# A change to a kernel

A Trainium2 kernel in raw Bass for eight cores. Each change is traced through the code before it is run; then its result is given, and at the end why.

## The inputs

From the reference program:

~~~python
D_MODEL = 1024
BATCH = 16
SEQ = 256
DEPTH = 1
DEC_BATCH = 8
DEC_SEQ = 2048
PAST_LEN = 256
GRID_W = 64
HEAD_DIM = 64
NA_HEADS = 8
NA_ROWS = 8
NA_COLS = 16
SWA_HEADS = 8
SWA_KV_HEADS = 2
SWA_GROUPS = SWA_HEADS // SWA_KV_HEADS
SWA_WINDOW = 128
BLOCK = 128
FFN_DIM = 2816
ROPE_BASE = 10000.0
EPS = 1e-6
NEG_INF = -1e30
N_MOD = 9
NA_WIDTH = NA_HEADS * HEAD_DIM
SWA_Q_WIDTH = SWA_HEADS * HEAD_DIM
SWA_KV_WIDTH = SWA_KV_HEADS * HEAD_DIM
IN_SPLITS = (NA_WIDTH, 2 * NA_WIDTH, 3 * NA_WIDTH,
             3 * NA_WIDTH + SWA_Q_WIDTH,
             3 * NA_WIDTH + SWA_Q_WIDTH + SWA_KV_WIDTH,
             3 * NA_WIDTH + SWA_Q_WIDTH + 2 * SWA_KV_WIDTH)
IN_COLS = IN_SPLITS[-1] + 2 * D_MODEL
def setup_inputs(seed: int = 0) -> dict:
    key = jax.random.key(seed)
    ks = jax.random.split(key, 32)
    nrm = lambda k, shape, s: jax.random.normal(k, shape, jnp.float32) * s
    D, F = D_MODEL, FFN_DIM
    return {
        "x_prompt": nrm(ks[0], (BATCH, SEQ, D), 1.0),
        "x_sample": nrm(ks[1], (DEC_BATCH, DEC_SEQ, D), 1.0),
        "cache_na_k": nrm(ks[2], (DEC_BATCH, DEPTH, PAST_LEN, NA_HEADS, HEAD_DIM), 1.0),
        "cache_na_v": nrm(ks[3], (DEC_BATCH, DEPTH, PAST_LEN, NA_HEADS, HEAD_DIM), 1.0),
        "cache_swa_k": nrm(ks[4], (DEC_BATCH, DEPTH, PAST_LEN, SWA_KV_HEADS, HEAD_DIM), 1.0),
        "cache_swa_v": nrm(ks[5], (DEC_BATCH, DEPTH, PAST_LEN, SWA_KV_HEADS, HEAD_DIM), 1.0),
        "c": nrm(ks[6], (DEC_BATCH, D), 1.0),
        "c_ctx": nrm(ks[7], (D,), 1.0),
        "w_ada": nrm(ks[8], (DEPTH, D, N_MOD * D), 0.5 * D ** -0.5),
        "b_ada": nrm(ks[9], (DEPTH, N_MOD * D), 0.01),
        "norm_ffn1": 1.0 + nrm(ks[10], (DEPTH, D), 0.01),
        "ffn1_w_gate": nrm(ks[11], (DEPTH, D, F), D ** -0.5),
        "ffn1_w_up": nrm(ks[12], (DEPTH, D, F), D ** -0.5),
        "ffn1_w_down": nrm(ks[13], (DEPTH, F, D), F ** -0.5),
        "norm_mix": 1.0 + nrm(ks[14], (DEPTH, D), 0.01),
        "w_in": nrm(ks[15], (DEPTH, D, IN_COLS), D ** -0.5),
        "na_rel_bias": nrm(ks[16], (DEPTH, NA_HEADS, 2 * NA_ROWS - 1, 2 * NA_COLS - 1), 0.1),
        "swa_sink": nrm(ks[17], (DEPTH, SWA_HEADS), 0.5),
        "w_branch_na": nrm(ks[18], (DEPTH, NA_WIDTH, D), NA_WIDTH ** -0.5),
        "w_branch_swa": nrm(ks[19], (DEPTH, SWA_Q_WIDTH, D), SWA_Q_WIDTH ** -0.5),
        "w_out": nrm(ks[20], (DEPTH, D, D), D ** -0.5),
        "norm_ffn2": 1.0 + nrm(ks[21], (DEPTH, D), 0.01),
        "ffn2_w_gate": nrm(ks[22], (DEPTH, D, F), D ** -0.5),
        "ffn2_w_up": nrm(ks[23], (DEPTH, D, F), D ** -0.5),
        "ffn2_w_down": nrm(ks[24], (DEPTH, F, D), F ** -0.5),
        "norm_final": 1.0 + nrm(ks[25], (D,), 0.01),
    }
~~~

## The kernel

This version passes the check below. Parts that the changes do not touch are left out, as marked.

~~~python
import numpy as np
from contextlib import ExitStack
import concourse.bass as bass
import concourse.mybir as mybir
from concourse.bass_utils import run_bass_kernel_spmd
F32 = mybir.dt.float32
BF16 = mybir.dt.bfloat16
AF = mybir.ActivationFunctionType
ALU = mybir.AluOpType
D = 1024
FF = 2816
NCH = 8
NF = 22
T = 2560
TS = 2048
TILE = 512
NT = 5
EPS = 1e-6
NEG = -30000.0
G = 2
NG = NF // G
# ... lines 22 to 33 left out
        self.b, self.need, self.full, self.done = b, need, full, done
# ... lines 35 to 38 left out
    def take(self, b, readers=1):
# ... lines 40 to 43 left out
    def ring(self, name, ids, readers=1):
        i = self.turn.get(name, 0)
        self.turn[name] = i + 1
        return self.take(ids[i % len(ids)], readers)
class Step:
    def __init__(self, br, c, kind, t, n, **more):
        self.br, self.c, self.kind, self.t, self.n = br, c, kind, t, n
# ... lines 51 to 53 left out
        self.first = self.final = False
# ... lines 55 to 78 left out
def build():
    nc = bass.Bass("TRN2", target_bir_lowering=False)
    def din(name, shape):
        return nc.dram_tensor(name, shape, F32, kind="ExternalInput").ap()
    def dout(name, shape):
        return nc.dram_tensor(name, shape, F32, kind="ExternalOutput").ap()
# ... lines 85 to 87 left out
    f1w = din("f1w", [NG, 128, 6144])
    f2w = din("f2w", [NG, 128, 6144])
    wv_na = din("wv_na", [128, 4096])
    wqk_na = din("wqk_na", [4, 128, 2048])
    wq_sw = din("wq_sw", [128, 4096])
    wk_sw = din("wk_sw", [128, 2048])
    wv_sw = din("wv_sw", [128, 1024])
# ... lines 95 to 97 left out
    ck_na = din("ck_na", [128, 1024])
    ck_sw = din("ck_sw", [128, 512])
    cv_na = din("cv_na", [128, 1024])
    cv_sw = din("cv_sw", [128, 256])
# ... lines 102 to 109 left out
    B = Banks()
    u_ada, u_st, u_pj, gu, dn, u_mg, u_wo = {}, {}, {}, {}, {}, {}, {}
    plan = []
# ... lines 113 to 128 stand in the diff
    for c in range(4):
        stores["kn", c, 4] = len(stores)
# ... lines 131 to 190 stand in the diff
    steps, units, biased, steps_end, ended = [], [], [], {}, []
# ... lines 192 to 195 left out
        before, slots[i] = slots[i], user
# ... lines 197 to 199 left out
        b, before = slot(uses)
        for j, key in enumerate(keys):
# ... lines 202 to 206 left out
    for br in range(2):
# ... lines 208 to 238 left out
        plan.append(("div", ended.pop(0)))
    for dc in range(NCH):
# ... lines 241 to 257 stand in the diff
        return n // 3 if n < 12 else n - 8
    with ExitStack() as st:
        def sem(name):
            return st.enter_context(nc.semaphore(name))
        ps_full = [sem(f"ps_full{i}") for i in range(8)]
# ... lines 263 to 274 stand in the diff
        d_mg = [sem(f"d_mg{i}") for i in range(2)]
        d_kv = [sem(f"d_kv{i}") for i in range(2)]
        d_y = sem("d_y")
        v_set, v_sc, a_sct, a_es = [sem(n) for n in ("v_set", "v_sc", "a_sct", "a_es")]
        d_st = [sem(f"d_st{i}") for i in range(4)]
        sq_full, sq_free = sem("sq_full"), sem("sq_free")
        rs_exp, tm_full, h_done, fin_norm = sem("rs_exp"), sem("tm_full"), sem("h_done"), sem("fin_norm")
# ... lines 282 to 288 stand in the diff
        sizes = {F32: 4, BF16: 2}
        BASE = 16512
        at = [BASE]
        def put(name, shape, dt, offset=None):
            size = sizes[dt] * int(np.prod(shape[1:]))
            if offset is None:
                offset = at[0]
                at[0] += -(-size // 32) * 32
            assert offset + size <= 229344, (name, offset + size)
            return nc.alloc_sbuf_tensor_at(name, shape, dt, offset=offset)
        hT = put("hT", [128, NCH, T], BF16)
        W0 = at[0]
        wslot = [put(f"wslot{i}", [128, 6144], BF16) for i in range(2)]
        ones_b = put("ones_b", [128, 128], BF16)
        one64 = put("one64", [128, 64], BF16)
        scal = put("scal", [128, 3, 3, NCH, 2], F32)
        prm = put("prm", [128, 124], F32)
        modT = put("modT", [128, 72, 2], F32)
        scT = put("scT", [128, NCH, 2], BF16)
# ... lines 308 to 313 stand in the diff
        gains = prm[:, 72:96].rearrange("p (i c) -> p i c", i=3)
# ... lines 315 to 317 left out
        xT = put("xT", [128, NT, NCH, TILE], F32, R0)
# ... lines 319 to 326 stand in the diff
        w_g = [put(f"w_g{i}", [128, 3072], BF16, W0 + (18432, 0)[i]) for i in range(2)]
        yT = put("yT", [128, NCH, T], BF16, R0)
        bias = [put(f"bias{i}", [128, 2, BIAS_N], BF16, R0 + (40960, 25600)[i]) for i in range(2)]
        qn = [put(f"qn{i}", [128, T], BF16, R0 + (81920, 56320)[i]) for i in range(2)]
        kn = [put(f"kn{i}", [128, T], BF16, R0 + (87040, 61440)[i]) for i in range(2)]
        osb = put("osb", [128, 2, 2, 512], F32, R0 + 66560)
        kvst = [rstd[:, 2, :], put("kvst", [128, 512], F32, R0 + 74752)[:]]
# ... lines 334 to 340 stand in the diff
        cks = put("cks", [128, 2, 256], BF16, R0 + 76800)
        cvs = put("cvs", [128, 2, 128], BF16, R0 + 77824)
        vs = put("vs", [128, 20, 128], BF16, R0 + 40960)
# ... lines 344 to 351 stand in the diff
            return 0 if t < 4 else 1
        def ffn_w(slot):
# ... lines 354 to 369 stand in the diff
            out, off = [], 0
# ... lines 371 to 387 left out
        def pe(e):
# ... lines 389 to 393 left out
            def fill(u, pairs):
                if u.step:
                    step_read(u.step)
                if u.need:
                    e.wait_ge(ps_free[u.b], u.need)
                n = len(pairs)
                for i, (out, lhs, rhs) in enumerate(pairs):
                    mm = e.matmul(out, lhs, rhs, start=(i == 0), stop=(i == n - 1))
                mm.then_inc(ps_full[u.b], 1)
            for p in plan:
# ... lines 404 to 419 left out
                elif what == "st":
# ... lines 421 to 426 left out
                    for c in range(NCH):
                        e.wait_ge(sq_full, (ph * NT + t) * NCH + c + 1)
                        mm = e.matmul(banks[u.b], ones_b[:], sqb[:, c, :], start=(c == 0), stop=(c == 7))
                        mm.then_inc(sq_free if c < 7 else ps_full[u.b], 1)
                elif what in ("gate", "up"):
                    ph, g, t, j = p[1:]
                    u = gu[ph, g, t, j, what]
# ... lines 434 to 440 stand in the diff
                        if g == 0 and j == 0 and what == "gate":
                            e.wait_ge(h_done, (ph * NT + t) * NCH + c + 1)
                        mm = e.matmul(banks[u.b], wv[:, c, j * 128:(j + 1) * 128], hT[:, c, tsl(t)], start=(c == 0),
                                      stop=(c == 7))
                    mm.then_inc(ps_full[u.b], 1)
                elif what == "dn":
# ... lines 447 to 453 stand in the diff
                    if u.need:
# ... lines 455 to 458 left out
                    mm.then_inc(ps_full[u.b], 1)
                elif what == "pj":
                    name, i, t = p[1:]
                    u = u_pj[p[1:]]
                    if name == "vn":
                        if t == 0:
# ... lines 465 to 481 stand in the diff
                        wv = w_qs if name == "qs" else w_ks
                        fill(u, [(banks[u.b], wv[:, k, i * 128:(i + 1) * 128], hT[:, k, tsl(t)]) for k in range(NCH)])
                    else:
                        if t == 0:
                            e.wait_ge(d_wvs, 16)
# ... lines 487 to 587 left out
                elif what == "mg":
# ... lines 589 to 594 left out
                    if dc == 0 and t == 0:
                        e.wait_ge(y_done, len(units))
                    bg1, bg2, bb1, bb2 = u_mg[dc, t]
                    fill(bg1, [(banks[bg1.b], wgv[:, k, 0:128], hT[:, k, tsl(t)]) for k in range(NCH)])
                    fill(bg2, [(banks[bg2.b], wgv[:, k, 128:256], hT[:, k, tsl(t)]) for k in range(NCH)])
# ... lines 600 to 612 stand in the diff
                e.wait_ge(ps_full[u.b], u.full)
                lo = slice(0, 64) if key[0] == "ks" else slice(0, 128)
                if n < 4:
                    if n == 0:
                        for t in (3, 4):
                            e.wait_ge(d_spill[t], 16)
# ... lines 619 to 625 left out
                e.copy(buf[lo, :], banks[u.b][lo, :]).then_inc(ps_free[u.b], 1)
            e.wait_ge(d_prm, 16)
            e.activation(scT[:], condT, AF.Silu).then_inc(a_sct, 1)
# ... lines 629 to 636 stand in the diff
                                e.wait_ge(d_x[t], 16)
# ... lines 638 to 659 left out
                elif what == "nm" and p[1] < 3:
                    ph, t, cs = p[1:]
                    for c in cs:
                        i = (ph * NT + t) * NCH + c
                        e.wait_ge(tm_full, i + 1)
                        e.activation(hT[:, c, tsl(t)], tmpn[:, i % 4, :], AF.Identity,
                                     bias=scal[:, ph, 1, c, kind(t):kind(t) + 1], scale=1.0).then_inc(h_done, 1)
# ... lines 667 to 677 stand in the diff
                    name, i, t = key = p[1:]
# ... lines 679 to 681 left out
                    elif name == "vn" and t % 2 == 1:
                        e.wait_ge(ps_full[u.b], u.full)
# ... lines 684 to 690 stand in the diff
                        old = steps[s.no - 4]
                        if old.final:
                            e.wait_ge(o_full, old.unit + 1)
                        else:
                            e.wait_ge(p_free, old.no - old.unit + 1)
# ... lines 696 to 725 left out
        def dve(e):
# ... lines 727 to 740 left out
            for p in plan:
# ... lines 742 to 764 left out
                elif what == "nm":
# ... lines 766 to 769 left out
                    for c in cs:
# ... lines 771 to 775 left out
                        if i >= 4:
                            e.wait_ge(h_done, i - 3)
                        e.scalar_tensor_tensor(tmpn[:, i % 4, :], xT[:, t, c, :], scal[:, ph, 0, c, kind(t):kind(t) + 1],
# ... lines 779 to 792 stand in the diff
                    ph, g, t, dc = p[1:]
                    u = dn[ph, g, t, dc]
                    e.wait_ge(ps_full[u.b], u.full)
# ... lines 796 to 803 left out
                elif what == "pj":
# ... lines 805 to 813 left out
                    elif name in ("qn", "kn"):
                        if i >= 2 and t == 0:
                            old = steps[steps_end[0, i - 2] - 1]
                            e.wait_ge(o_full, old.unit + 1)
                        if i == 1 and t == 0:
# ... lines 819 to 829 stand in the diff
                    else:
                        dst = qs[i % 2][:, tsl(t)] if name == "qs" else ks[:, i, tsl(t)]
# ... lines 832 to 871 left out
                elif what == "mg":
# ... lines 873 to 879 left out
                    for ug, ub, i in ((bg1, bb1, 0), (bg2, bb2, 2)):
                        e.wait_ge(ps_free[ug.b], ug.done)
                        e.wait_ge(ps_full[ub.b], ub.full)
                        e.tensor_tensor(tmpn[:, i + n % 2, :], banks[ub.b], tmpn[:, i + n % 2, :], ALU.mult
# ... lines 884 to 917 stand in the diff
                if dc >= 2:
# ... lines 919 to 981 stand in the diff
                        if s.c < 2:
# ... lines 983 to 991 left out
                elif what == "pj" and p[1] in ("qs", "ks") and p[3] < 4:
# ... lines 993 to 999 left out
                    e.wait_ge(r_mul, n + 1)
# ... lines 1001 to 1018 stand in the diff
                u = dn[0, NG - 1, t, 7]
                e.wait_ge(ps_free[u.b], u.done)
                e.dma_start(out=scrX[t], in_=xT[:, t].rearrange("p c n -> p (c n)")).then_inc(d_spill[t], 16)
# ... lines 1022 to 1046 left out
            for n in range(len(ropes)):
# ... lines 1048 to 1050 left out
                load = cs_load(n) + 2
                if (n == len(ropes) - 1 or cs_load(n + 1) != cs_load(n)) and load < 16:
# ... lines 1053 to 1059 stand in the diff
                for h in range(2):
                    e.wait_ge(fin_norm, 8 * t + 4 * h + 4)
                    e.dma_start(out=y_fm[t, :, h * 2048:(h + 1) * 2048],
                                in_=xT[:, t, 4 * h:4 * h + 4].rearrange("p c n -> p (c n)")).then_inc(d_y, 16)
# ... lines 1064 to 1068 left out
        with nc.Block() as block:
# ... lines 1070 to 1081 left out
            @block.sync
# ... lines 1083 to 1088 stand in the diff
    col = (tok % 64).astype(np.float32)
    freqs = np.power(np.float32(10000.0), -np.arange(16, dtype=np.float32) / np.float32(16)).astype(np.float32)
    cos = np.zeros((128, TS), np.float32)
    sin = np.zeros((128, TS), np.float32)
    for p in range(128):
        d = p % 64
        pos = row if d < 32 else col
        dd = d % 32
# ... lines 1097 to 1106 stand in the diff
def _bias_index():
    ri, ci = np.arange(128) // 16, np.arange(128) % 16
    dr, dc, ok = [], [], []
# ... lines 1110 to 1125 left out
    return np.concatenate(dr, axis=1), np.concatenate(dc, axis=1), np.concatenate(ok, axis=1)
# ... lines 1127 to 1129 left out
def _prep(x_prompt, x_sample, cache_na_k, cache_na_v, cache_swa_k, cache_swa_v, c, c_ctx,
# ... lines 1131 to 1135 left out
    x_prompt, x_sample = f(x_prompt), f(x_sample)
    def ffn_blocks(wg, wu, wd):
        gate = f(wg)[0].reshape(8, 128, NG, 256).transpose(2, 1, 0, 3).reshape(NG, 128, 2048)
        up = f(wu)[0].reshape(8, 128, NG, 256).transpose(2, 1, 0, 3).reshape(NG, 128, 2048)
        down = f(wd)[0].reshape(NG, 2, 128, D).transpose(0, 2, 1, 3).reshape(NG, 128, 2048)
        return tight(np.concatenate([gate, up, down], axis=2))
# ... lines 1142 to 1149 left out
    for dc in range(NCH):
        cs = slice(dc * 128, (dc + 1) * 128)
        gates = np.concatenate([w[:, 2304:3328][:, cs], w[:, 3328:4352][:, cs]], axis=1)
        branches = np.concatenate([wbn[:, cs], wbs[:, cs]], axis=1)
        mg.append(np.concatenate([rows(gates).reshape(128, 2048), rows(branches, 4).reshape(128, 1024)], axis=1))
# ... lines 1155 to 1172 left out
    cnk, cnv, csk, csv = f(cache_na_k), f(cache_na_v), f(cache_swa_k), f(cache_swa_v)
# ... lines 1174 to 1180 stand in the diff
        m["ck_na"] = tight(cnk[i, 0].reshape(256, 4, 128).transpose(2, 1, 0).reshape(128, 1024))
# ... lines 1182 to 1187 left out
def _run(in_maps):
    if "nc" not in _NC_CACHE:
        _NC_CACHE["nc"] = build()
# ... lines 1191 to 1197 stand in the diff
        "nv_na": [R[i]["nv_na"].reshape(512, 8, 64) for i in range(8)],
# ... lines 1199 to 1206 left out
~~~

## The check

Each version is built for the chip and then run in the instruction-level simulator with its race detector on. The run must end, and the outputs must be finite and agree with the reference within bounds. A version can fail by a data race, a semaphore race, a deadlock, NaN or inf, wrong values, a read of memory that it has not written, or a refusal by the build. The simulator fills memory that was never written with NaN and refuses most reads of bytes that still belong to an earlier tile. The race detector takes semaphore waits and drains, with what follows from them, as order. Queue order serves between TensorE's matmuls and transposes, except in the row-tile case below; on another engine it does not order a compute instruction's write after an earlier compute instruction's read, whatever the distance. It also counts as data races, when nothing orders them, two engines on one PSUM bank and 32-partition quadrant, reads included; two matmuls from different row tiles of one tiling mode into one bank and quadrant; and two Pool instructions in which different Q7 cores both read or both write the same 16 partitions, the cores being counted from each operand's start partition. A wait on an engine's compute instruction covers its earlier compute instructions. Most reads of SBUF or PSUM bytes last written under another tensor's name are refused, padding included.

## Change 1, to the kernel above

~~~diff
--- before.py
+++ after.py
@@ -113,16 +113,34 @@
     def ada(piece):
         u_ada[piece] = B.take(7)
         plan.append(("ada", piece))
+        if piece >= 4 and piece + 3 < 18:
+            plan.append(("ld_ada", piece + 3))
     def norm(n, t):
         u_st[n, t] = B.take(7)
         plan.append(("st", n, t))
     def proj(*key):
         readers = 2 if key in stores else 1
-        u_pj[key] = B.ring("pj", (6, 7), readers)
+        u_pj[key] = B.ring("pj", range(6), readers)
         plan.append(("pj",) + key)
     def down(ph, g, t, dc):
         dn[ph, g, t, dc] = B.ring("dn", (4, 5, 6))
         plan.append(("dn", ph, g, t, dc))
+        if t == 4 and dc == 7 and g + 2 < NG:
+            plan.append(("ld_d", ph, g + 2))
+    def squares(n, t, cs=range(NCH)):
+        plan.append(("sq", n, t, cs))
+    def scale(n, t, cs=range(NCH)):
+        plan.append(("nm", n, t, cs))
+    def out_proj(t, sq=None, nm=None):
+        for dc in range(NCH):
+            u_wo[t, dc] = B.ring("gu", range(4))
+            plan.append(("wo", t, dc))
+            if nm:
+                scale(*nm, range(dc, dc + 1))
+            if sq and dc in (2, 4):
+                squares(*sq, range(2 * dc - 4, 2 * dc))
+        if sq:
+            norm(*sq)
     stores = {}
     for blk in range(16, 20):
         stores["vn", 0, blk] = len(stores)
@@ -131,60 +149,86 @@
     stores["vs", 0, 4] = len(stores)
     for kv in range(2):
         stores["ks", kv, 4] = len(stores)
+    FIRST = [(g, t) for t in range(NT) for g in range(2)]
+    MIDDLE = [(g, t) for g in range(2, NG - 2) for t in range(NT)]
+    LAST = ([(9, 0), (9, 1), (10, 0), (9, 2), (10, 1), (9, 3), (10, 2), (9, 4), (10, 3), (10, 4)],
+            [(9, 0), (9, 1), (10, 0), (10, 1), (9, 2), (10, 2), (9, 3), (10, 3), (9, 4), (10, 4)])
+    SQ = {0: {(0, 1): (0, 2), (0, 2): (0, 3), (0, 3): (0, 4), (9, 2): (1, 0), (9, 3): (1, 1), (9, 4): (1, 2)},
+          2: {(1, 0): (2, 2), (1, 1): (2, 3), (0, 2): (2, 4), (9, 2): (3, 0), (10, 2): (3, 1), (10, 3): (3, 2), (10, 4): (3, 3)}}
+    NM = {0: {(1, 1): (0, 2), (1, 2): (0, 3), (1, 3): (0, 4), (10, 1): (1, 0), (10, 2): (1, 1), (10, 3): (1, 2)},
+          2: {(0, 0): (2, 1), (0, 1): (2, 2), (1, 2): (2, 4), (10, 2): (3, 0), (9, 3): (3, 1), (9, 4): (3, 2)}}
+    fsteps, fno = [], {}
     def feed_forward(ph):
-        pend = None
-        for g in range(NG):
-            for t in range(NT):
-                early = (0, t + 1) if ph == 0 and g == 0 and 1 <= t < 4 else None
-                late = (ph + 1, t - 2) if g == NG - 1 and t >= 2 else None
-                nm = early or late
-                for j in range(G):
-                    for half in range(2):
-                        what = ("gate", "up")[half]
-                        gu[ph, g, t, j, what] = B.ring("gu", range(4))
-                        plan.append((what, ph, g, t, j))
-                        if half == 0 and ph == 0 and g == 0 and t == 1 and j == 0:
-                            ada(4)
-                            ada(5)
-                        if half == 1 and ph == 0 and g > 0 and j == 1 and (t == 1 or (t == 3 and g in (2, 4))):
-                            ada(6 + len([1 for p in u_ada if p >= 6]))
-                        if half == 0 and nm and j == 0:
-                            norm(*nm)
-                        if ph == 2 and g == 0 and t == 0 and j == 1 and half == 0:
-                            norm(2, 4)
-                        if pend is not None:
-                            for dc in range(4 * j + 2 * half, 4 * j + 2 * half + 2):
-                                down(ph, *pend, dc)
-                                if nm and j == 1:
-                                    plan.append(("nm",) + nm + (range(2 * dc - 8, 2 * dc - 6),))
-                if ph == 2 and g == 0 and t == 0:
-                    plan.append(("nm", 2, 4, range(8)))
-                if ph == 0 and g == 0 and t < 3:
-                    plan.append(("sq", 0, t + 2))
-                if g == NG - 1 and 1 <= t:
-                    plan.append(("sq", ph + 1, t - 1))
-                pend = (g, t)
-        norm(ph + 1, 3)
-        for dc in range(8):
-            down(ph, *pend, dc)
-            plan.append(("nm", ph + 1, 3, range(dc, dc + 1)))
-        plan.append(("sq", ph + 1, 4))
-    plan.append(("sq", 0, 0))
+        pend = []
+        for g, t in FIRST + MIDDLE + LAST[ph // 2]:
+            fno[ph, g, t] = len(fsteps)
+            fsteps.append((ph, g, t))
+            first = ph == 0 and g < 2 and t == 0
+            sq, nm = SQ[ph].get((g, t)), NM[ph].get((g, t))
+            todo = []
+            if not first:
+                todo = [(*key, dc) for key in pend for dc in range(NCH)]
+                pend = []
+            if ph == 0 and (g, t) == (0, 1):
+                pend = [todo[8][:2]]
+                todo = todo[:8]
+            if ph == 2 and (g, t) in ((0, 1), (0, 2)):
+                out_proj(t + 2, nm=(2, 3) if t == 2 else None)
+            for q in range(4):
+                j, what = q // 2, ("gate", "up")[q % 2]
+                gu[ph, g, t, j, what] = B.ring("gu", range(4))
+                plan.append((what, ph, g, t, j))
+                if q == 3 and t == 4 and g + 2 < NG:
+                    plan.append(("ld_gu", ph, g + 2))
+                if ph == 0 and (g, t, q) == (0, 1, 0):
+                    for piece in (4, 5):
+                        ada(piece)
+                if ph == 0 and g > 0 and q == 3 and (t == 1 or (t == 3 and g in (2, 4))):
+                    ada(6 + len([1 for p in u_ada if p >= 6]))
+                if sq and q < 2:
+                    squares(*sq, range(4 * q, 4 * q + 4))
+                if sq and q == 3:
+                    norm(*sq)
+                if (ph, g, t) == (0, 1, 0) and q == 1:
+                    norm(0, 1)
+                n = len(todo) // 4
+                for i, (g1, t1, dc) in enumerate(todo[n * q:n * q + n]):
+                    down(ph, g1, t1, dc)
+                    if nm and i < 2:
+                        scale(*nm, range(2 * q + i, 2 * q + i + 1))
+                if nm and not todo:
+                    scale(*nm, range(2 * q, 2 * q + 2))
+                if (ph, g, t) == (0, 1, 0) and q >= 2:
+                    scale(0, 1, range(4 * q - 8, 4 * q - 4))
+            if (ph, g, t) == (0, 0, 0):
+                squares(0, 1)
+            pend.append((g, t))
+        if ph == 0:
+            squares(1, 3)
+        for dc in range(NCH):
+            down(ph, *pend[0], dc)
+            if ph == 2:
+                scale(3, 3, range(dc, dc + 1))
+    for piece in range(4):
+        plan.append(("ld_ada", piece))
+    plan += [("ld_gu", 0, 0), ("ld_gu", 0, 1), ("ld_d", 0, 0), ("ld_ada", 4), ("ld_ada", 5), ("ld_d", 0, 1), ("ld_ada", 6)]
+    squares(0, 0)
     norm(0, 0)
     for piece in range(4):
         ada(piece)
-    plan.append(("nm", 0, 0, range(8)))
-    plan.append(("sq", 0, 1))
-    norm(0, 1)
-    plan.append(("nm", 0, 1, range(8)))
+    scale(0, 0)
     feed_forward(0)
+    plan.append(("mixers",))
     for t in range(NT):
         if t == 1:
+            squares(1, 4)
             norm(1, 4)
         for b in range(4):
             proj("vn", 0, 4 * t + b)
-            if t == 1:
-                plan.append(("nm", 1, 4, range(2 * b, 2 * b + 2)))
+            if t == 0 and b == 1:
+                norm(1, 3)
+            if t < 2 and b >= 2:
+                scale(1, 3 + t, range(4 * b - 8, 4 * b - 4))
         proj("qn", 0, t)
         proj("kn", 0, t)
     before_att = list(B.freed)
@@ -241,17 +285,14 @@
         for t in range(NT):
             u_mg[dc, t] = [B.ring("mg", range(4)) for _ in range(4)]
             plan.append(("mg", dc, t))
-    for t in range(NT):
-        for dc in range(NCH):
-            u_wo[t, dc] = B.ring("wo", range(6))
-        plan.append(("wo", t))
-        plan.append(("sq", 2, t))
-        if t >= 1:
-            norm(2, t - 1)
-            plan.append(("nm", 2, t - 1, range(8)))
+    plan += [("ld_gu", 2, 0), ("ld_gu", 2, 1), ("ld_d", 2, 0), ("ld_d", 2, 1)]
+    out_proj(0)
+    out_proj(1, sq=(2, 0))
+    out_proj(2, sq=(2, 1), nm=(2, 0))
     feed_forward(2)
+    squares(3, 4)
     norm(3, 4)
-    plan.append(("nm", 3, 4, range(8)))
+    scale(3, 4)
     ropes = [(p[1], p[2], p[3]) for p in plan if p[0] == "pj" and p[1] in ("qs", "ks") and p[3] < 4]
     rope_no = {r: i for i, r in enumerate(ropes)}
     def cs_load(n):
@@ -263,12 +304,13 @@
         ps_free = [sem(f"ps_free{i}") for i in range(8)]
         d_prm, d_band = sem("d_prm"), sem("d_band")
         d_x = [sem(f"d_x{i}") for i in range(NT)]
-        d_ada = [sem(f"d_ada{i}") for i in range(3)]
-        d_ws = [sem(f"d_ws{i}") for i in range(2)]
+        d_ada = [sem(f"d_ada{i}") for i in range(4)]
+        d_wg = [sem(f"d_wg{i}") for i in range(2)]
+        d_wd = [sem(f"d_wd{i}") for i in range(2)]
         d_spill = [sem(f"d_spill{i}") for i in range(NT)]
         d_xt2 = [sem(f"d_xt2_{i}") for i in range(NT)]
         d_wvn, d_wqn, d_wsk, d_wvs = [sem(n) for n in ("d_wvn", "d_wks", "d_wqs", "d_wvs")]
-        d_wqk = [sem(f"d_wqk{i}") for i in range(2)]
+        d_wqk = [sem(f"d_wqk{i}") for i in range(4)]
         d_bias = [sem(f"d_bias{i}") for i in range(2)]
         d_ck, d_cv, d_wo = sem("d_ck"), sem("d_cv"), sem("d_wo")
         d_cs = [sem(f"d_cs{i}") for i in range(2)]
@@ -282,7 +324,6 @@
         s_full, l_full, p_full, p_free = sem("s_full"), sem("l_full"), sem("p_full"), sem("p_free")
         o_full, o_ev, o_ln, o_rec, y_done = [sem(n) for n in ("o_full", "o_ev", "o_ln", "o_rec", "y_done")]
         r_dve, r_mul, r_done = sem("r_dve"), sem("r_mul"), sem("r_done")
-        hp_done = sem("hp_done")
         m_done, m_sg = sem("m_done"), sem("m_sg")
         ps = st.enter_context(nc.psum_tensor("ps", [128, 8, 512], F32))
         banks = [ps[:, i, :] for i in range(8)]
@@ -308,6 +349,7 @@
         es = put("es", [128, 4], F32)
         sqb = put("sqb", [128, NCH, 512], BF16)
         rstd = put("rstd", [128, 3, 512], F32)
+        ada3 = put("ada3", [128, 4096], BF16, at[0])
         tmpn = put("tmpn", [128, 4, 512], F32)
         R0 = at[0]
         badaT = prm[:, 0:72]
@@ -319,8 +361,8 @@
         actb = [put(f"actb{i}", [128, 2, 512], BF16, R0 + 81920 + 2048 * i) for i in range(3)]
         sgb = [put(f"sgb{i}", [128, 512], F32, R0 + 88064 + 2048 * i) for i in range(2)]
         adas = [put(f"adas{i}", [128, 4096], BF16, R0 + 92160 + 8192 * i) for i in range(3)]
-        w_vn = put("w_vn", [128, NCH, 512], BF16, W0 + 12288)
-        w_qk = [put(f"w_qk{i}", [128, NCH, 256], BF16, W0 + (20480, 0)[i]) for i in range(2)]
+        w_vn = put("w_vn", [128, NCH, 512], BF16, R0)
+        w_qk = [put(f"w_qk{i}", [128, NCH, 256], BF16, (R0 + 8192, W0, W0 + 20480)[i]) for i in range(3)]
         w_qs = put("w_qs", [128, NCH, 512], BF16, W0 + 4096)
         w_ks = put("w_ks", [128, NCH, 256], BF16, W0 + 12288)
         w_vs = put("w_vs", [128, NCH, 128], BF16, W0 + 16384)
@@ -334,7 +376,6 @@
         vst = [put(f"vst{i}", [128, 512], F32, R0 + 56320 + 2048 * i) for i in range(4)]
         band = put("band", [128, 3, TILE], BF16, R0 + 110592)
         ropet = put("ropet", [128, 4, 512], F32, R0 + 102400)
-        hP = put("hP", [128, 4, NCH, TILE], BF16, R0)
         vn = put("vn", [128, 20, 512], BF16, R0 + 92160)
         cvn = put("cvn", [128, 2, 512], BF16, R0 + 116736)
         ckn = put("ckn", [128, 4, 256], BF16, R0 + 118784)
@@ -344,8 +385,8 @@
         csT = put("csT", [128, 2, 2, TILE], F32, R0 + 81920)
         ks = put("ks", [128, 2, T], BF16, R0 + 92160)
         qs = [put(f"qs{i}", [128, T], BF16, R0 + (56320, 61440)[i]) for i in range(2)]
-        mT = put("mT", [128, NT, NCH, TILE], BF16, R0 + 49152)
-        wo = put("wo", [128, NCH, D], BF16, R0 + 90112)
+        mT = [put(f"mT{t}", [128, NCH, TILE], BF16, R0 + (40960 + 8192 * t if t < 4 else 108544)) for t in range(NT)]
+        wo = put("wo", [128, NCH, D], BF16, R0 + 92160)
         def tsl(t):
             return slice(t * TILE, (t + 1) * TILE)
         def kind(t):
@@ -354,16 +395,15 @@
             w = wslot[slot]
             return (w[:, 0:2048].rearrange("p (c n) -> p c n", c=8), w[:, 2048:4096].rearrange("p (c n) -> p c n", c=8),
                     w[:, 4096:6144].rearrange("p (j n) -> p j n", j=G))
+        def w_qk_of(c):
+            return w_qk[(0, 1, 2, 1)[c]]
         def ada_w(piece):
-            return wslot[1][:, 0:4096] if piece == 3 else adas[(piece - 1) % 3 if piece >= 4 else piece][:]
+            return ada3[:] if piece == 3 else adas[(piece - 1) % 3 if piece >= 4 else piece][:]
         def d_ada_of(piece):
-            return d_ws[1] if piece == 3 else d_ada[(piece - 1) % 3 if piece >= 4 else piece]
+            return d_ada[3] if piece == 3 else d_ada[(piece - 1) % 3 if piece >= 4 else piece]
         ADA_LOADS = {p: 16 if p <= 3 else 16 * ((p - 4) // 3 + 2) for p in range(18)}
-        FFN_LOADS, loads = {}, [0, 16]
-        for ph in (0, 2):
-            for g in range(NG):
-                loads[g % 2] += 16
-                FFN_LOADS[ph, g] = loads[g % 2]
+        def ffn_loads(ph, g):
+            return 16 * (g // 2 + 1 + (0 if ph == 0 else (NG + 1 - g % 2) // 2))
         def grid(ap):
             return ap.rearrange("p (r c) -> p r c", c=64)
         def rects(s):
@@ -434,7 +474,7 @@
                     wgv, wuv, wdv = ffn_w(g % 2)
                     wv = wgv if what == "gate" else wuv
                     if t == 0 and j == 0 and what == "gate":
-                        e.wait_ge(d_ws[g % 2], FFN_LOADS[ph, g])
+                        e.wait_ge(d_wg[g % 2], ffn_loads(ph, g))
                     if u.need:
                         e.wait_ge(ps_free[u.b], u.need)
                     for c in range(NCH):
@@ -447,7 +487,9 @@
                     ph, g, t, dc = p[1:]
                     u = dn[ph, g, t, dc]
                     wdv = ffn_w(g % 2)[2]
-                    k = ((0 if ph == 0 else NG) + g) * NT + t
+                    k = fno[ph, g, t]
+                    if t == 0 and dc == 0:
+                        e.wait_ge(d_wd[g % 2], ffn_loads(ph, g))
                     if dc == 0:
                         u1 = gu[ph, g, t, 1, "up"]
                         e.wait_ge(ps_free[u1.b], u1.done)
@@ -465,17 +507,16 @@
                             e.wait_ge(d_wvn, 16)
                         if t == 16:
                             e.wait_ge(h_done, 2 * NT * NCH)
-                        if t < 16:
-                            e.wait_ge(hp_done, t // 4 + 1)
-                            keys = [hP[:, t // 4, k, 128 * (t % 4):128 * (t % 4) + 128] for k in range(NCH)]
-                        else:
-                            keys = [hT[:, k, t * 128:(t + 1) * 128] for k in range(NCH)]
+                        e.wait_ge(h_done, (NT + t // 4 + 1) * NCH)
+                        at0 = t // 4 * TILE
+                        keys = [hT[:, k, at0 + t % 4:at0 + TILE:4] if t < 16 else hT[:, k, t * 128:(t + 1) * 128]
+                                for k in range(NCH)]
                         fill(u, [(banks[u.b], keys[k], w_vn[:, k, :]) for k in range(NCH)])
                     elif name in ("qn", "kn"):
                         if t == 0:
-                            e.wait_ge(d_wqk[i % 2], 16 * (i // 2 + 1))
+                            e.wait_ge(d_wqk[i], 16)
                         at0 = 0 if name == "qn" else 128
-                        fill(u, [(banks[u.b], w_qk[i % 2][:, k, at0:at0 + 128], hT[:, k, tsl(t)]) for k in range(NCH)])
+                        fill(u, [(banks[u.b], w_qk_of(i)[:, k, at0:at0 + 128], hT[:, k, tsl(t)]) for k in range(NCH)])
                     elif name in ("qs", "ks"):
                         if t == 0 and i == 0:
                             e.wait_ge(d_wqn if name == "ks" else d_wsk, 16)
@@ -600,13 +641,13 @@
                     fill(bb1, [(banks[bb1.b], wbv[:, k, 0:128], yT[:, k, tsl(t)]) for k in range(4)])
                     fill(bb2, [(banks[bb2.b], wbv[:, k, 128:256], yT[:, 4 + k, tsl(t)]) for k in range(4)])
                 elif what == "wo":
-                    t = p[1]
-                    if t == 0:
+                    t, dc = p[1:]
+                    if t == 0 and dc == 0:
                         e.wait_ge(d_wo, 16)
-                    e.wait_ge(m_done, 7 * NT + t + 1)
-                    for dc in range(NCH):
-                        u = u_wo[t, dc]
-                        fill(u, [(banks[u.b], wo[:, k, dc * 128:(dc + 1) * 128], mT[:, t, k, :]) for k in range(NCH)])
+                    if dc == 0:
+                        e.wait_ge(m_done, 7 * NT + t + 1)
+                    u = u_wo[t, dc]
+                    fill(u, [(banks[u.b], wo[:, k, dc * 128:(dc + 1) * 128], mT[t][:, k, :]) for k in range(NCH)])
         def act(e):
             def store(key):
                 u, n = u_pj[key], stores[key]
@@ -629,8 +670,8 @@
             for p in plan:
                 what = p[0]
                 if what == "sq":
-                    ph, t = p[1:]
-                    for c in range(NCH):
+                    ph, t, cs = p[1:]
+                    for c in cs:
                         i = (ph * NT + t) * NCH + c
                         if ph == 0:
                             if c == 0:
@@ -667,11 +708,10 @@
                 elif what == "gate":
                     ph, g, t, j = p[1:]
                     ug = gu[ph, g, t, j, "gate"]
-                    i = 2 * (((0 if ph == 0 else NG) + g) * NT + t) + j
+                    i = 2 * fno[ph, g, t] + j
                     e.wait_ge(ps_full[ug.b], ug.full)
                     if i >= 2:
-                        k = (i - 2) // 2
-                        u = gu[0 if k < NG * NT else 2, k // NT % NG, k % NT, i % 2, "up"]
+                        u = gu[(*fsteps[(i - 2) // 2], j, "up")]
                         e.wait_ge(ps_free[u.b], u.done)
                     e.activation(sgb[i % 2][:], banks[ug.b], AF.Silu).then_inc(ps_free[ug.b], 1)
                 elif what == "pj":
@@ -684,7 +724,11 @@
                         e.copy(vn[:, t, :], banks[u.b]).then_inc(ps_free[u.b], 1)
                     elif name == "qn" and i == 0:
                         e.wait_ge(ps_full[u.b], u.full)
-                        e.copy(qn[0][:, tsl(t)], banks[u.b]).then_inc(ps_free[u.b], 1)
+                        if t == 4:
+                            e.copy(qn[0][:, tsl(t)], banks[u.b]).then_inc(ps_free[u.b], 1)
+                        else:
+                            e.copy(qn[0][:, tsl(t)].rearrange("p (r b c) -> p r c b", r=8, b=4),
+                                   banks[u.b].rearrange("p (r c b) -> p r c b", r=8, b=4)).then_inc(ps_free[u.b], 1)
                 elif what == "S":
                     s = p[1]
                     if s.no >= 4:
@@ -779,14 +823,13 @@
                                                rstd[:, n % 3, :], ALU.mult, ALU.mult).then_inc(tm_full, 1)
                 elif what == "up":
                     ph, g, t, j = p[1:]
-                    k = ((0 if ph == 0 else NG) + g) * NT + t
+                    k = fno[ph, g, t]
                     i = 2 * k + j
                     bg, bu = gu[ph, g, t, j, "gate"], gu[ph, g, t, j, "up"]
                     e.wait_ge(ps_full[bu.b], bu.full)
                     e.wait_ge(ps_free[bg.b], bg.done)
-                    if j == 0 and k >= 3 and (ph == 0 or k >= NG * NT + 3):
-                        old = k - 3 - (0 if ph == 0 else NG * NT)
-                        u = dn[ph, old // NT, old % NT, 7]
+                    if j == 0 and k >= 3 and fsteps[k - 3][0] == ph:
+                        u = dn[(*fsteps[k - 3], 7)]
                         e.wait_ge(ps_full[u.b], u.full)
                     e.tensor_tensor(actb[k % 3][:, j, :], banks[bu.b], sgb[i % 2][:], ALU.mult).then_inc(ps_free[bu.b], 1)
                 elif what == "dn":
@@ -819,11 +862,12 @@
                             for d in d_st:
                                 e.wait_ge(d, 16)
                         dst = (qn if name == "qn" else kn)[i % 2][:, tsl(t)]
-                        if name == "qn" or t == 4:
+                        if t == 4:
                             e.tensor_copy(dst, banks[u.b]).then_inc(ps_free[u.b], 1)
                         else:
-                            e.tensor_copy(dst.rearrange("p (b r c) -> p r b c", b=4, r=8),
-                                          banks[u.b].rearrange("p (r b c) -> p r b c", r=8, b=4)).then_inc(ps_free[u.b], 1)
+                            form = "p (r b c) -> p r c b" if name == "qn" else "p (b r c) -> p r c b"
+                            e.tensor_copy(dst.rearrange(form, b=4, r=8), banks[u.b].rearrange("p (r c b) -> p r c b", r=8, b=4)
+                                          ).then_inc(ps_free[u.b], 1)
                     elif name == "vs":
                         e.tensor_copy(vs[:, 4 * t:4 * t + 4, :].rearrange("p b n -> p (b n)"), banks[u.b]
                                       ).then_inc(ps_free[u.b], 1)
@@ -884,34 +928,32 @@
                                         ).then_inc(ps_free[ub.b], 1)
                     e.wait_ge(ps_free[bb1.b], bb1.done)
                     e.wait_ge(ps_free[bb2.b], bb2.done)
-                    e.tensor_tensor(mT[:, t, dc, :], tmpn[:, n % 2, :], tmpn[:, 2 + n % 2, :], ALU.add).then_inc(m_done, 1)
+                    e.tensor_tensor(mT[t][:, dc, :], tmpn[:, n % 2, :], tmpn[:, 2 + n % 2, :], ALU.add).then_inc(m_done, 1)
                 elif what == "wo":
-                    t = p[1]
-                    e.wait_ge(d_xt2[t], 16)
-                    for dc in range(NCH):
-                        u = u_wo[t, dc]
-                        e.wait_ge(ps_full[u.b], u.full)
-                        e.scalar_tensor_tensor(xT[:, t, dc, :], banks[u.b], scal[:, 1, 2, dc, kind(t):kind(t) + 1],
-                                               xT[:, t, dc, :], ALU.mult, ALU.add).then_inc(ps_free[u.b], 1)
+                    t, dc = p[1:]
+                    if dc == 0:
+                        e.wait_ge(d_xt2[t], 16)
+                    u = u_wo[t, dc]
+                    e.wait_ge(ps_full[u.b], u.full)
+                    e.scalar_tensor_tensor(xT[:, t, dc, :], banks[u.b], scal[:, 1, 2, dc, kind(t):kind(t) + 1],
+                                           xT[:, t, dc, :], ALU.mult, ALU.add).then_inc(ps_free[u.b], 1)
         def pool(e):
             def ada_load(piece):
                 if piece >= 4:
                     u = u_ada[piece - 4 if piece <= 6 else piece - 3]
                     e.wait_ge(ps_full[u.b], u.full)
                 e.dma_start(out=ada_w(piece), in_=w_ada[piece]).then_inc(d_ada_of(piece), 16)
-            def ffn_load(ph, g):
+            def ffn_load(part, ph, g):
                 if g >= 2:
-                    u = dn[ph, g - 2, 4, 7]
-                    e.wait_ge(ps_full[u.b], u.full)
-                elif ph == 0 and g == 1:
-                    u = u_ada[3]
+                    u = gu[ph, g - 2, 4, 1, "up"] if part == "ld_gu" else dn[ph, g - 2, 4, 7]
                     e.wait_ge(ps_full[u.b], u.full)
                 elif ph == 2:
                     u = u_mg[7, 4][3]
                     e.wait_ge(ps_full[u.b], u.full)
-                e.dma_start(out=wslot[g % 2][:], in_=(f1w if ph == 0 else f2w)[g]).then_inc(d_ws[g % 2], 16)
+                cols, d = (slice(0, 4096), d_wg) if part == "ld_gu" else (slice(4096, 6144), d_wd)
+                e.dma_start(out=wslot[g % 2][:, cols], in_=(f1w if ph == 0 else f2w)[g][:, cols]).then_inc(d[g % 2], 16)
             def qk_load(c):
-                e.dma_start(out=w_qk[c % 2][:].rearrange("p k n -> p (k n)"), in_=wqk_na[c]).then_inc(d_wqk[c % 2], 16)
+                e.dma_start(out=w_qk_of(c)[:].rearrange("p k n -> p (k n)"), in_=wqk_na[c]).then_inc(d_wqk[c], 16)
             def bias_load(c):
                 e.dma_start(out=bias[c % 2][:].rearrange("p h n -> p (h n)"), in_=bias_in[c]).then_inc(d_bias[c % 2], 16)
             def mg_load(dc):
@@ -919,63 +961,49 @@
                     u = u_mg[dc - 2, 4][3]
                     e.wait_ge(ps_full[u.b], u.full)
                 e.dma_start(out=w_g[dc % 2][:], in_=w_mg[dc]).then_inc(d_mg[dc % 2], 16)
-            for piece in range(4):
-                ada_load(piece)
-            ffn_load(0, 0)
-            ada_load(4)
-            ada_load(5)
-            ffn_load(0, 1)
-            for piece in (6, 7, 8):
-                ada_load(piece)
-            later = {2: (9,), 3: (10, 11), 4: (12,), 5: (13, 14), 6: (15,), 7: (16,), 8: (17,)}
-            for g in range(2, NG):
-                ffn_load(0, g)
-                for piece in later.get(g, ()):
-                    ada_load(piece)
-            u = dn[0, 9, 4, 7]
-            e.wait_ge(ps_full[u.b], u.full)
-            e.dma_start(out=w_vn[:].rearrange("p k n -> p (k n)"), in_=wv_na).then_inc(d_wvn, 16)
-            qk_load(0)
-            u = u_ada[17]
-            e.wait_ge(ps_full[u.b], u.full)
-            e.dma_start(out=ckn[:].rearrange("p c n -> p (c n)"), in_=ck_na).then_inc(d_ck, 16)
-            e.dma_start(out=cvn[:].rearrange("p m n -> p (m n)"), in_=cv_na).then_inc(d_cv, 16)
-            for t in range(4):
-                if t == 0:
-                    e.wait_ge(d_spill[0], 16)
-                    e.wait_ge(d_spill[1], 16)
-                e.wait_ge(h_done, (NT + t + 1) * NCH)
-                for b in range(4):
-                    ins = e.tensor_copy(hP[:, t, :, 128 * b:128 * b + 128].rearrange("p k (r c) -> p k r c", c=16),
-                                        hT[:, :, tsl(t)].rearrange("p k (r c) -> p k r c", c=64)[:, :, :, 16 * b:16 * b + 16])
-                ins.then_inc(hp_done, 1)
-            u = dn[0, 10, 4, 7]
-            e.wait_ge(ps_full[u.b], u.full)
-            qk_load(1)
-            e.wait_ge(tm_full, 2 * NT * NCH)
-            for t in range(NT):
-                e.wait_ge(d_spill[t], 16)
-            bias_load(0)
-            e.dma_start(out=cks[:].rearrange("p c n -> p (c n)"), in_=ck_sw).then_inc(d_ck, 16)
-            e.dma_start(out=cvs[:].rearrange("p m n -> p (m n)"), in_=cv_sw).then_inc(d_cv, 16)
-            u = u_pj["vn", 0, 19]
-            e.wait_ge(ps_full[u.b], u.full)
-            bias_load(1)
-            e.dma_start(out=w_qs[:].rearrange("p k n -> p (k n)"), in_=wq_sw).then_inc(d_wsk, 16)
-            e.dma_start(out=w_ks[:].rearrange("p k n -> p (k n)"), in_=wk_sw).then_inc(d_wqn, 16)
-            e.dma_start(out=w_vs[:].rearrange("p k n -> p (k n)"), in_=wv_sw).then_inc(d_wvs, 16)
-            u = u_pj["kn", 0, 4]
-            e.wait_ge(ps_full[u.b], u.full)
-            qk_load(2)
+            def mixer_loads():
+                u = u_ada[17]
+                e.wait_ge(ps_full[u.b], u.full)
+                e.dma_start(out=ckn[:].rearrange("p c n -> p (c n)"), in_=ck_na).then_inc(d_ck, 16)
+                e.dma_start(out=cvn[:].rearrange("p m n -> p (m n)"), in_=cv_na).then_inc(d_cv, 16)
+                e.wait_ge(tm_full, (NT + 1) * NCH)
+                e.wait_ge(d_spill[0], 16)
+                e.dma_start(out=w_vn[:].rearrange("p k n -> p (k n)"), in_=wv_na).then_inc(d_wvn, 16)
+                qk_load(0)
+                u = dn[0, 10, 4, 7]
+                e.wait_ge(ps_full[u.b], u.full)
+                qk_load(1)
+                e.wait_ge(tm_full, (NT + 4) * NCH)
+                for t in range(1, 4):
+                    e.wait_ge(d_spill[t], 16)
+                bias_load(0)
+                e.wait_ge(tm_full, 2 * NT * NCH)
+                e.wait_ge(d_spill[4], 16)
+                e.dma_start(out=cks[:].rearrange("p c n -> p (c n)"), in_=ck_sw).then_inc(d_ck, 16)
+                e.dma_start(out=cvs[:].rearrange("p m n -> p (m n)"), in_=cv_sw).then_inc(d_cv, 16)
+                bias_load(1)
+                e.dma_start(out=w_qs[:].rearrange("p k n -> p (k n)"), in_=wq_sw).then_inc(d_wsk, 16)
+                e.dma_start(out=w_ks[:].rearrange("p k n -> p (k n)"), in_=wk_sw).then_inc(d_wqn, 16)
+                e.dma_start(out=w_vs[:].rearrange("p k n -> p (k n)"), in_=wv_sw).then_inc(d_wvs, 16)
+                qk_load(2)
             for p in plan:
                 what = p[0]
-                if what == "div":
+                if what == "ld_ada":
+                    ada_load(p[1])
+                elif what in ("ld_gu", "ld_d"):
+                    ffn_load(*p)
+                elif what == "mixers":
+                    mixer_loads()
+                elif what == "div":
                     s = p[1]
                     n = s.unit
                     e.wait_ge(o_rec, n + 1)
                     e.wait_ge(o_ev, n + 1)
-                    e.tensor_tensor(yT[:, 4 * s.br + s.c, tsl(s.t)], osb[:, n % 2, 0, :], rstd[:, n % 2, :], ALU.mult
-                                    ).then_inc(y_done, 1)
+                    dst, o, r = yT[:, 4 * s.br + s.c, tsl(s.t)], osb[:, n % 2, 0, :], rstd[:, n % 2, :]
+                    if s.br == 0 and s.t < 4:
+                        dst = dst.rearrange("p (r c b) -> p r b c", r=8, b=4)
+                        o, r = [a.rearrange("p (r b c) -> p r b c", r=8, b=4) for a in (o, r)]
+                    e.tensor_tensor(dst, o, r, ALU.mult).then_inc(y_done, 1)
                     if s.br == 0 and s.t == 4:
                         if s.c == 0:
                             qk_load(3)
@@ -1001,18 +1029,16 @@
                     e.tensor_tensor(dst, ropet[:, 2 * (n % 2), :], ropet[:, 2 * (n % 2) + 1, :], ALU.add).then_inc(r_done, 1)
                 elif what == "mg" and p[2] == 4 and p[1] < 6:
                     mg_load(p[1] + 2)
-            for g in range(NG):
-                ffn_load(2, g)
         def sp(e):
             e.dma_start(out=prm[:], in_=prm_in).then_inc(d_prm, 16)
             def x_load(t):
                 e.dma_start(out=xT[:, t].rearrange("p c n -> p (c n)"), in_=x_fm[t]).then_inc(d_x[t], 16)
             x_load(0)
-            e.wait_ge(d_ada[1], 16)
+            e.wait_ge(d_ada[3], 16)
             x_load(1)
-            e.wait_ge(d_ws[1], 16)
+            e.wait_ge(d_wg[1], 16)
             x_load(2)
-            e.wait_ge(d_ws[0], 16)
+            e.wait_ge(d_ada[1], 32)
             x_load(3)
             x_load(4)
             for t in range(NT):
@@ -1053,7 +1079,7 @@
                     e.wait_ge(r_done, n + 1)
                     load_cs(load)
             for t in range(NT):
-                u = u_mg[7, 4][3] if t < 3 else u_wo[1 if t == 3 else 3, 7]
+                u = u_mg[7, 4][3] if t < 2 else u_wo[(0, 2, 3)[t - 2], 7]
                 e.wait_ge(ps_full[u.b], u.full)
                 e.dma_start(out=xT[:, t].rearrange("p c n -> p (c n)"), in_=scrX[t]).then_inc(d_xt2[t], 16)
             for t in range(NT):
@@ -1083,6 +1109,7 @@
             def _(e):
                 sp(e)
     return nc
+ORDER = np.arange(TILE).reshape(8, 4, 16).transpose(0, 2, 1).reshape(-1)
 def _consts():
     tok = np.arange(TS)
     row = (tok // 64).astype(np.float32)
@@ -1097,10 +1124,12 @@
         ang = (pos * freqs[dd % 16]).astype(np.float32)
         cos[p] = np.cos(ang)
         sin[p] = np.sin(ang) * (-1.0 if dd < 16 else 1.0)
-    kj = np.arange(128)[:, None]
-    qi = np.arange(128)[None, :]
+    tok = ORDER[:128]
+    kj, qi = tok[:, None], tok[None, :]
     free, low, high = np.zeros((128, 128)), np.where(kj <= qi, 0.0, NEG), np.where(kj >= qi, 0.0, NEG)
     band = np.concatenate([low, free, high, high, low, free, high, low, free, high, low, free], axis=1).astype(np.float32)
+    at = (np.arange(4)[:, None] * TILE + ORDER[None, :]).reshape(-1)
+    cos, sin = cos[:, at], sin[:, at]
     cs = np.stack([cos.reshape(128, 4, TILE), sin.reshape(128, 4, TILE)], axis=2).transpose(1, 0, 2, 3)
     return dict(c_cs=np.ascontiguousarray(cs.reshape(4, 128, 1024)),
                 c_band=np.ascontiguousarray(band))
@@ -1174,7 +1203,7 @@
     in_maps = []
     for i in range(8):
         m = dict(shared)
-        x = np.concatenate([x_sample[i], x_prompt[2 * i], x_prompt[2 * i + 1]], axis=0)
+        x = np.concatenate([x_sample[i].reshape(4, TILE, D)[:, ORDER].reshape(TS, D), x_prompt[2 * i], x_prompt[2 * i + 1]], axis=0)
         m["x_fm"] = tight(x.reshape(NT, TILE, 8, 128).transpose(0, 3, 2, 1).reshape(NT, 128, 4096))
         m["prm_in"] = tight(np.concatenate(vectors + [cc[i], cx], axis=0).reshape(120, 128).T)
         m["prm_in"] = tight(np.concatenate([m["prm_in"], sinks], axis=1))
@@ -1191,7 +1220,8 @@
     res = run_bass_kernel_spmd(_NC_CACHE["nc"], in_maps, core_ids=list(range(8)))
     R = res.results
     y = [R[i]["y_fm"].reshape(NT, 128, 8, TILE).transpose(0, 3, 2, 1).reshape(T, D) for i in range(8)]
-    y_sample = np.stack([y[i][:TS] for i in range(8)], axis=0)
+    back = np.argsort(ORDER)
+    y_sample = np.stack([y[i][:TS].reshape(4, TILE, D)[:, back].reshape(TS, D) for i in range(8)], axis=0)
     y_prompt = np.stack([y[i // 2][TS + (i % 2) * 256:TS + (i % 2 + 1) * 256] for i in range(16)], axis=0)
     own = {
         "nk_na": [R[i]["nk_na"].reshape(4, 2, 64, 512).transpose(3, 0, 1, 2).reshape(512, 8, 64) for i in range(8)],
~~~

### Trace

1. The hunks in order.
 - Plan: the `pj` ring moves from banks 6,7 to 0-5. `ld_ada`, `ld_gu`, `ld_d` and `mixers` become plan entries. `squares`, `scale` and `out_proj` are added.
 - `feed_forward` is rewritten over `FIRST`, `MIDDLE`, `LAST`, `SQ`, `NM`, `fno`. `norm(1,3)` and `norm(1,4)` move into the projections.
 - Out-projection joins the `gu` ring, partly inside phase 2.
 - Semaphores: `d_wg`/`d_wd` replace `d_ws`; four `d_ada`; four `d_wqk`; `hp_done` goes.
 - Memory: `ada3` on `tmpn`; `w_vn` and `w_qk[0]` on `xT`; `hP` removed; `mT` split in five; `wo` at R0+92160.
 - PE, ACT, DVE: strided `hT` keys, permuted `qn`/`kn`, `fno` indices, `wo` per `dc`.
 - Pool loads follow the plan; `div` permutes. SP waits and reload guards change.
 - Host: `ORDER` permutes sample tokens, `cos`/`sin`, band, output.

2. Token order. `ORDER` places token r*64+b*16+c at position r*64+c*4+b. The keys `hT[:, k, at0 + t % 4:at0 + TILE:4]` are 128 columns of fixed b in (r, c) order, which is what `hP` held. `kn` goes (r c b) to (b r c), `qn` goes to (r b c), and `div` maps (r b c) back. The first 128 positions hold tokens 0-127, so the band with `ORDER[:128]` matches, and `cos[:, at]` likewise. `argsort(ORDER)` undoes it on the host. Whether the unpermuted prompt tile uses the band is in left-out lines. The printed values close.

3. Memory. `ada3` takes 4096*2 = 8192 bytes, exactly `tmpn`. `tmpn` is first written by `scale(0, 0)`, after `ada(3)` in the plan. `w_vn` (R0 to 8192) and `w_qk[0]` (to 12288) lie in `xT[0]` (to 16384); the load waits on `tm_full` (NT+1)*NCH and `d_spill[0]`. `bias[0]` starts at R0+40960, in `xT[2]` and perhaps beyond; it waits for tiles up to 3. `mT[0]` at 40960-49152 sits in `xT[2]`, whose reload waits on `u_wo[0,7]`. `mT[1]` and `mT[2]` sit in `xT[3]`, which waits on `u_wo[2,7]`; `mT[3]` in `xT[4]` waits on `u_wo[3,7]`. `wo` ends at 108544, where `mT[4]` begins. These close.

4. Loads and counts. `ffn_loads(0,0)` = 16, `(0,10)` = 96, `(2,0)` = 16*(1+6) = 112; for odd g, `(0,9)` = 80 and `(2,1)` = 96. The loads per slot are six and five, so the counts agree. `ld_gu` for g+2 waits on the last `up` of g; `ld_d` waits on the last `dn`. `ada` piece 7 goes to `adas[0]` after `u_ada[4]`. Closed.

5. First trips of phase 0. Steps (0,0) and (1,0) are `first`, so `pend` becomes [(0,0),(1,0)]. At (0,1) `todo` is cut to the eight of (0,0) and `pend` = [(1,0),(0,1)]. At (1,1) `todo` has sixteen, and from then on one step lags. For `actb`, step k=4 is (0,2) and waits on `dn` of `fsteps[1]` = (1,0), issued in (1,1). Closed.

6. Last trips of phase 0. `LAST[0]` runs (9,0),(9,1),(10,0),(9,2),(10,1),(9,3),(10,2),(9,4),(10,3),(10,4). `SQ[0]` has (9,2): (1,0), the squares of `xT[0]` after the whole first FFN. Is tile 0 complete there? Its last contribution is `dn[0,10,0,*]`. When (9,2) begins, `pend` is [(10,0)], so those eight downs are the `todo` of (9,2), two per q.

 The plan inside (9,2) is therefore:
 - q=0: gate j0, sq(1,0) c 0-3, dn 0, 1
 - q=1: up j0, sq(1,0) c 4-7, dn 2, 3
 - q=2: gate j1, dn 4, 5
 - q=3: up j1, st(1,0), dn 6, 7

 The appends confirm it: `squares(*sq, ...)` and `if sq and q == 3: norm(*sq)` both stand before the loop calling `down`.

7. Can the engines get through? On PE, `st` comes before dn 6 and 7 and runs `e.wait_ge(sq_full, (ph * NT + t) * NCH + c + 1)` for c up to 7. With ph=1, t=0 that demands 48 squares. On ACT, square 7 must read `xT[0]` chunk 7 after DVE adds dn 7. The wait for ph 1 is among left-out lines, but the read needs it: the earlier plan put `sq` of a tile after all its downs. With that wait, ACT waits for DVE's eviction of dn 7, DVE waits for PE's dn 7, and PE stands at `st`, ahead of dn 7. The cycle closes.

8. A second cycle exists in the same step. ACT runs sq 0-7 before gate j1. DVE reaches up j1 before dn 6 and 7 and runs `e.wait_ge(ps_free[bg.b], bg.done)`, which needs ACT's gate j1. ACT cannot pass sq 6. So ACT and DVE block each other even without PE's `st`. The Trainium skill's page on PSUM describes the ScalarE and VectorE queues as strict FIFO and matmuls as in program order, so no engine can step around its wait.

9. Might an older count satisfy the wait? `u.done` for `dn[0,10,0,7]` is the bank's release count for that very use, and its ring banks 4-6 rise only with evictions in order. No earlier use reaches it. Had ACT no such wait, it would read `xT[0]` beside DVE's writes, which is a race instead. The earlier kernel passed with this ACT read behind DVE writes, so an ordering wait is there.

10. The mirror in phase 2. `LAST[1]` runs (10,0),(10,1),(9,2): the downs of (10,0) are issued in (10,1), and sq (3,0) follows in (9,2). Likewise (10,2) follows (9,2), which issued the downs of (10,1). Phase 2 has the needed lag of one step; phase 0 lacks it at (9,2), (9,3) and (9,4). The table at `squares(1, 3)` is sound, since (10,4) issued dn (10,3).

11. Weighing. Layout, counts and permutation closed on the printed lines. The fault in step 7 does not depend on timing: the plan puts the statistics of tile 0, and its squares, ahead of the downs that complete it. The forecast is a stop at step (9,2) of phase 0, with PE on `sq_full`, ACT on a `dn` release and DVE on a gate release. A race in place of it would need a missing ACT wait, which is less likely.

Verdict before the run: it deadlocks (chance of passing: 6 in 100).

### Result

The version deadlocked.

~~~text
DeadlockException: Deadlock detected!
simulate(): machine quiescent with 5 timeline(s) still parked — deadlock:
  Core 0: DVE waits for ACT, ACT waits for DVE.
  Core 0: DVE is stuck at I-17036 (EventSemaphore, just before kernel.py:834): ps_free2 (Sem110) is 48 and must be >= 49. ACT I-13518 (Activation, kernel.py:716) would add 1, but comes 8 instructions after I-13510, where ACT is stuck; 145 more instructions would add to it.
  Core 0: ACT is stuck at I-13510 (EventSemaphore, just before kernel.py:689): ps_free5 (Sem113) is 127 and must be >= 128. DVE I-17040 (TensorScalarPtr, kernel.py:845) would add 1, but comes 4 instructions after I-17036, where DVE is stuck; 171 more instructions would add to it.
  Core 0: SP is stuck at I-20734 (EventSemaphore, just before kernel.py:1047): ps_free6 (Sem114) is 127 and must be >= 128. DVE I-17043 (TensorScalarPtr, kernel.py:845) would add 1, but comes 7 instructions after I-17036, where DVE is stuck; 175 more instructions would add to it.
  Core 0: PL is stuck at I-20397 (EventSemaphore, just before kernel.py:967): ps_full7 (Sem107) is 22 and must be >= 24. PE I-3802 (Matmult, kernel.py:469) would add 1, but comes 3 instructions after I-3799, where PE is stuck; 22 more instructions would add to it.
  Core 0: PE is stuck at I-3799 (EventSemaphore, just before kernel.py:469): sq_full (Sem169) is 46 and must be >= 47. ACT I-13512 (Activation, kernel.py:689) would add 1, but comes 2 instructions after I-13510, where ACT is stuck; 113 more instructions would add to it.
~~~

## Trying a fix

Step 8 found it at (9, 2): DVE's ps_free2 49 is the release by ACT's second gate, and ACT's ps_free5 128 is the seventh square's down. PE's sq_full 47 follows as in step 7. Step 10's other entries, (9, 3) and (9, 4), repeat the slip.

~~~diff
--- before.py
+++ after.py
@@ -154,7 +154,7 @@
     LAST = ([(9, 0), (9, 1), (10, 0), (9, 2), (10, 1), (9, 3), (10, 2), (9, 4), (10, 3), (10, 4)],
             [(9, 0), (9, 1), (10, 0), (10, 1), (9, 2), (10, 2), (9, 3), (10, 3), (9, 4), (10, 4)])
-    SQ = {0: {(0, 1): (0, 2), (0, 2): (0, 3), (0, 3): (0, 4), (9, 2): (1, 0), (9, 3): (1, 1), (9, 4): (1, 2)},
+    SQ = {0: {(0, 1): (0, 2), (0, 2): (0, 3), (0, 3): (0, 4), (10, 1): (1, 0), (10, 2): (1, 1), (10, 3): (1, 2)},
           2: {(1, 0): (2, 2), (1, 1): (2, 3), (0, 2): (2, 4), (9, 2): (3, 0), (10, 2): (3, 1), (10, 3): (3, 2), (10, 4): (3, 3)}}
-    NM = {0: {(1, 1): (0, 2), (1, 2): (0, 3), (1, 3): (0, 4), (10, 1): (1, 0), (10, 2): (1, 1), (10, 3): (1, 2)},
+    NM = {0: {(1, 1): (0, 2), (1, 2): (0, 3), (1, 3): (0, 4), (9, 3): (1, 0), (9, 4): (1, 1), (10, 4): (1, 2)},
           2: {(0, 0): (2, 1), (0, 1): (2, 2), (1, 2): (2, 4), (10, 2): (3, 0), (9, 3): (3, 1), (9, 4): (3, 2)}}
     fsteps, fno = [], {}
~~~

The downs of (10, 0), (10, 1) and (10, 2) are planned in (9, 2), (9, 3) and (9, 4). Their squares now stand one step later, in (10, 1), (10, 2) and (10, 3), and the scaling one step after that. Norm order, load counts and memory stay; each hT tile is rewritten after its last gate and up matmuls. The main risk is a fault in the mixers or phase 2, which the run had not reached. Chance of passing: 80 in 100.

The patched version passed the check.

The run confirms that the cycle is gone and that nothing behind it fails the check; the patched version was not run on a chip. The patch cures the fault by plan order alone and adds no wait. It gives up only the earlier places of three tiles' squares, statistics and scaling in phase 0. The entries for tiles 1 and 2 were mended with tile 0's and not tested alone. No other printed entry needs it.

## Why change 1 failed

A square that waits for a down's eviction must not stand in ACT's queue ahead of a gate that DVE has to see released before that eviction, and the statistics that count the square must not stand in PE's queue ahead of that down. Planning squares and statistics behind the downs meets both conditions, but a square may stand ahead of its down where neither is broken: six of the eight squares did so here and completed. The rule comes from the Trainium skill's PSUM page: ScalarE and VectorE queues are strict FIFO, and matmuls are in program order. Before the change, `plan.append(("sq", ph + 1, t - 1))` stood after the whole step that issued those downs. A chip would hang on the same waits (not run).

The trace in hindsight. The forecast was right, and by the reported cause. Steps 6 and 8 decided it; "ACT cannot pass sq 6" is where ACT stopped.

Step 7 is false where ACT waits for dn 7 and "DVE waits for PE's dn 7": ACT stops one chunk earlier, and DVE stands at the second "up", waiting for ACT's gate. PE is held up by the cycle and is not part of the pair reported.

Steps 7 and 9 rested on a left-out ACT wait, which the message bears out.

Step 1 is false in one detail: `norm(1, 4)` stood among the projections before the change too, and it is its squares that moved there. The verdict does not rest on this.

Step 10 named all three `SQ` entries that the patched version moves.

To carry over. When tables interleave one stage's squares with another stage's matmuls, expand the plan for each such step into the engines' in-order queues. From each wait, follow the instruction that must satisfy it and everything ahead of that instruction in its own queue, the gate and up waits included, and check that the path never comes back to the wait.
